# A change to a kernel

A Trainium2 kernel in raw Bass. Each change is traced through the code before it is run; then its result is given, and at the end why.

## The inputs

From the reference program:

~~~python
D_MODEL = 1024
BATCH = 1
SEQ = 512
DEPTH = 1
GRID_W = 64
CTX_LEN = 256
N_HEADS = 16
Q_RANK = 256
KV_RANK = 128
NOPE_DIM = 64
ROPE_DIM = 32
V_DIM = 64
ROPE_THETA = 10000.0
Q_BLOCK = 128
ATTN_SCALE = (NOPE_DIM + ROPE_DIM) ** -0.5
CONV_CH = D_MODEL
CONV_WIDTH = 31
CONV_HALF = CONV_WIDTH // 2
P_HEADS = 8
N_KEYS = 128
N_EXPERTS = N_KEYS * N_KEYS
P_DK = 256
P_TOPK = 16
P_CHUNK = 128
EPS = 1e-6
OFF_Q = 0
OFF_KV = Q_RANK
OFF_CONV = Q_RANK + KV_RANK + ROPE_DIM
OFF_GATE = OFF_CONV + 2 * CONV_CH
N_IN = OFF_GATE + 2 * D_MODEL
DEPTH_2 = 2
N_MIXERS = 2
N_A = (DEPTH_2 + 1) // 2
N_B = DEPTH_2 // 2
A_HEADS = 16
A_QK_DIM = 64
A_V_DIM = 64
A_KV_RANK = 256
IDX_HEADS = 8
IDX_DIM = 64
TOPK_MAX = 256
A_SPLITS = [A_HEADS * A_QK_DIM,
            A_HEADS * A_QK_DIM + A_KV_RANK,
            A_HEADS * A_QK_DIM + A_KV_RANK + IDX_HEADS * IDX_DIM,
            A_HEADS * A_QK_DIM + A_KV_RANK + IDX_HEADS * IDX_DIM + IDX_DIM]
A_IN = A_SPLITS[-1] + IDX_HEADS
def setup_inputs(seed=0):
    out = dict(first_inputs(seed))
    for name, value in second_inputs(seed + 1).items():
        if name != "x":
            out[name + "_2"] = value
    return out
def setup_inputs(seed=0):
    import zlib
    import numpy as np
    out = dict(_drawn_inputs(seed))
    spreads = {}
    factors = {'ctx': 3.555,
     'norm1_g': 5.769,
     'q_norm_g': 8.0,
     'kv_norm_g': 8.0,
     'conv_b': 6.969,
     'conv_ln_g': 5.741,
     'conv_ln_b': 8.0,
     'ada_b_2': 3.517,
     'a_kv_norm_2': 8.0,
     'b_subln_2': 8.0}
    for name, (base, spread) in spreads.items():
        noise = np.random.default_rng([zlib.crc32(name.encode()), seed]).standard_normal(out[name].shape)
        drawn = base * np.exp(spread * noise) if base else spread * noise
        out[name] = __import__('jax').numpy.asarray(drawn.astype(out[name].dtype))
    for name, factor in factors.items():
        out[name] = (out[name] * factor).astype(out[name].dtype)
    return out
~~~

## The kernel

This version passes the check below. Parts that the changes do not touch are left out, as marked.

~~~python
from contextlib import ExitStack
import numpy as np
import concourse.bass as bass
from concourse import mybir
F32 = mybir.dt.float32
F32R = mybir.dt.float32r
U32 = mybir.dt.uint32
ACT = mybir.ActivationFunctionType
ALU = mybir.AluOpType
AX = mybir.AxisListType
P = 128
D = 1024
KC = D // P
T = 512
TC = 256
TB = T // P
KEYS = T + TC
HEADS = 16
PAIRS = HEADS // 2
NOPE, ROPE, VD = 64, 32, 64
QK = NOPE + ROPE
# ... lines 22 to 29 stand in the diff
EPS1, EPS2 = 1e-6, 1e-5
NEG = -1e30
# ... lines 32 to 40 left out
RING = 4
# ... lines 42 to 45 left out
R_MLA = R_GATE + 4
R_WO = R_MLA + 2
R_PW = R_WO + 2
R_OUT = R_PW + 2
# ... lines 50 to 52 left out
R_UV = R_G + 9
R_DSA_IN = R_UV + 44
# ... lines 55 to 57 left out
R_DIFF = R_MLP1 + 16
# ... lines 59 to 61 left out
CHUNK_ROUNDS = NK // RING
# ... lines 63 to 65 left out
MODX_N = 32 + 96
# ... lines 67 to 76 left out
BIAS_Z = 640
# ... lines 78 to 82 left out
def build(nc, w_all, w_mods, w_modr, c_rows, x_t, ctx_t, pack, trig, sub_keys, rel_bias, bias_hot, b_lambda, out):
    gates_dram = nc.dram_tensor("gates_scratch", [16, P, T], F32).ap()
    peer_gate_dram = nc.dram_tensor("peer_gate_scratch", [16, P, P * 32], F32).ap()
    act_dram = nc.dram_tensor("act_scratch", [EARLY, P, RING, T], F32).ap()
    bias_row_dram = nc.dram_tensor("bias_row_scratch", [HEADS, P, BIAS_Z], F32)
    bias_rows = bias_row_dram.ap()
    with ExitStack() as ctx:
        def sem(name):
            return ctx.enter_context(nc.semaphore(name))
# ... lines 92 to 99 left out
        X = at(56, "X", [P, KC, T])
        RH = at(72, "RH", [P, KC, T], F32R)
        RL = at(88, "RL", [P, KC, T], F32R)
        sq = [at(104 + 2 * j, f"sq{j}", [P, T]) for j in range(2)]
        root = at(108, "root", [P, T])
        rinv = at(110, "rinv", [P, T])
        t_sb = [at(112 + 2 * j, f"t_sb{j}", [P, T]) for j in range(2)]
        f_sb = [at(116 + 2 * j, f"f_sb{j}", [P, T]) for j in range(2)]
        pk = at(120, "pk", [P, PACK])
        ident = at(122.5, "ident", [P, P])
        ones = at(123, "ones", [P, P])
        MOD = at(123.5, "MOD", [P, MOD_UP, 2])
        MODX = at(123.625, "MODX", [P, MODX_N])
        MOD2 = MODX[:, 32:MODX_N]
        gain = at(124.25, "gain", [P, 8, 2])
# ... lines 115 to 123 left out
        ypad = at(S, "ypad", [P, KC, T + 2 * HALF_W])
# ... lines 125 to 127 left out
        CKH = at(S + 31, "CKH", [P, KEYS], F32R)
# ... lines 129 to 141 left out
        Mg = at(S + 17, "Mg", [P, KC, T])
        gate_sb = at(S + 33, "gate_sb", [P, KC, T])
        VH = at(S + 49, "VH", [P, KC, T], F32R)
        VL = at(S + 65, "VL", [P, KC, T], F32R)
# ... lines 146 to 171 left out
        WH = [at(S + 32 + 8 * j, f"WH{j}", [P, RING, T], F32R) for j in range(2)]
        WL = [at(S + 48 + 8 * j, f"WL{j}", [P, RING, T], F32R) for j in range(2)]
        ge = [at(S + 64 + 2 * j, f"ge{j}", [P, T]) for j in range(RING)]
        wf = [at(S + 72 + 2 * j, f"wf{j}", [P, T]) for j in range(2)]
        KVH = at(S, "KVH", [P, 2, T], F32R)
# ... lines 177 to 201 left out
        Y2 = at(S + 64, "Y2", [P, KC, T])
        ps = ctx.enter_context(nc.psum_tensor("ps", [P, 8, T], F32))
        psf = ps[:].rearrange("p b t -> p (b t)")
        def bank(b, n=T):
            return psf[:, b * T:b * T + n]
        def col(name, k=0, n=1):
            c = _cols[name] + k
            return pk[:, c:c + n]
# ... lines 210 to 212 left out
        hi_done, lo_done, unit_done = sem("hi_done"), sem("lo_done"), sem("unit_done")
# ... lines 214 to 218 left out
        met = {n: sem(f"met_{n}") for n in ("pe", "act", "dve")}
        sq_done, sq_used, sums_done, root_done, rinv_done = (
            sem("sq_done"), sem("sq_used"), sem("sums_done"), sem("root_done"), sem("rinv_done"))
        norm_t, norm_f, norm_lo = sem("norm_t"), sem("norm_f"), sem("norm_lo")
        centred = sem("centred")
        x_made = sem("x_made")
# ... lines 225 to 230 left out
        s_done, max_done, exp_done, p_done, tp_done, tp_evac, pv_done, o_hi, o_lo = (
            sem("s_done"), sem("max_done"), sem("exp_done"), sem("p_done"), sem("tp_done"),
# ... lines 233 to 239 stand in the diff
        g_out = [sem(f"g_out{j}") for j in range(2)]
        gl_in = [sem(f"gl_in{j}") for j in range(2)]
# ... lines 242 to 244 left out
        w_done, wh_done, wl_done, acc_mm, acc_done = (
            sem("w_done"), sem("wh_done"), sem("wl_done"), sem("acc_mm"), sem("acc_done"))
# ... lines 247 to 254 left out
        out_done = sem("out_done")
# ... lines 256 to 265 left out
        def meet(e, who, tally):
            tally["meet"] += 1
            e.drain().then_inc(met[who], 1)
            for n in met:
                if n != who:
                    e.wait_ge(met[n], tally["meet"])
# ... lines 272 to 282 left out
        def hi_ahead(act, r, j):
            split_hi(act, *ahead(r, j))
        def lo_ahead(dve, r, j):
            split_lo(dve, *ahead(r, j))
        def product(slot, weight_tiles, out_ap, rhs_pairs, start=True, stop=True):
            last = None
            n = len(weight_tiles)
            for x, (k, (rh, rl)) in enumerate(zip(weight_tiles, rhs_pairs)):
                nc.tensor.matmul(out_ap, w_hi[slot][:, k, :], rh, start=start and x == 0, stop=False)
                nc.tensor.matmul(out_ap, w_hi[slot][:, k, :], rl, start=False, stop=False)
                last = nc.tensor.matmul(out_ap, w_lo[slot][:, k, :], rh, start=False,
                                        stop=stop and x == n - 1)
            return last
        def slab(h, l, lo=0, n=8):
            return [(h[:, k, :], l[:, k, :]) for k in range(lo, lo + n)]
# ... lines 298 to 303 stand in the diff
                                      start=(k == 0), stop=(k == 7))
            mm.then_inc(mod_used, 1)
        def act_squares(act, tl, src, n, w, ready=None):
            for k in range(n):
                if ready is not None:
                    ready(k)
                if tl["sq"] >= 2:
                    act.wait_ge(sq_used, tl["sq"] - 1)
# ... lines 312 to 325 stand in the diff
                act.wait_ge(rinv_done, tl["root"])
            nc.scalar.activation(root[:, 0:w], bank(b, w), ACT.Sqrt, bias=eps[:, e:e + 1],
                                 scale=1.0 / (n * P)).then_inc(root_done, 1)
            tl["root"] += 1
        def dve_rinv(dve, tl, w):
            tl["root"] += 1
# ... lines 332 to 357 stand in the diff
                    if tl["lo"] >= 2:
                        act.wait_ge(norm_lo, tl["lo"] - 1)
                    nc.scalar.activation(hi(k), t_sb[g % 2][:, 0:w], func, bias=b(k), scale=a(k))
                    nc.scalar.activation(f_sb[g % 2][:, 0:w], t_sb[g % 2][:, 0:w], func, bias=b(k),
                                         scale=a(k)).then_inc(norm_f, 1)
                    tl["lo"] += 1
                else:
                    nc.scalar.activation(dst(k), t_sb[g % 2][:, 0:w], func, bias=b(k),
                                         scale=a(k)).then_inc(norm_f, 1)
                tl["f"] += 1
                tl["t"] += 1
# ... lines 369 to 386 stand in the diff
            dve.drain()
        def act_centred(act, tl):
            def ready(k):
                tl["cen"] += 1
                act.wait_ge(centred, tl["cen"])
            return ready
        xk = lambda k: X[:, k, :]
        rhk = lambda k: RH[:, k, :]
        rlk = lambda k: RL[:, k, :]
        def pe_dense8(pe, r0, evac, pairs, tl=None):
            for n in range(8):
                if n >= 4:
                    pe.wait_ge(evac, n - 3)
                pe_unit(pe, r0 + n // 4, n % 4, n % 4, pairs).then_inc(unit_done, 1)
                if tl is not None and n >= 2:
                    pe_mean(pe, tl, xk, n - 2, made=True)
            if tl is not None:
                pe_mean(pe, tl, xk, 6, made=True)
                pe_mean(pe, tl, xk, 7, made=True)
        @block.sync
        def _(sp):
# ... lines 408 to 445 left out
            for u in range(3 * RING + 1):
                weights(R_DSA_IN + u // RING, u % RING)
# ... lines 448 to 451 left out
            for j in range(1, RING):
                weights(R_DSA_IN + 3, j)
# ... lines 454 to 462 stand in the diff
            g.memset(ones[:], 1.0)
            g.memset(ident[:], 0.0)
            g.memset(eps[:, 0:1], EPS1)
            g.memset(eps[:, 1:2], EPS2)
            g.memset(ypad[:], 0.0)
# ... lines 468 to 494 left out
            for b in range(1, TB):
                pool.wait_ge(ix_scored, b)
                blk = score[b][:, b * P:(b + 1) * P]
                g.affine_select(out=blk, in_=blk, compare_op=ALU.is_ge, fill=LOWEST, base=0,
# ... lines 499 to 505 stand in the diff
                            pool.wait_ge(att[a]["mx"], 8 * (p - 1))
                        src = bass.AP(bias_row_dram, (2 * p + m) * P * BIAS_Z + P - 1,
                                      [[BIAS_Z - 1, P], [1, T]])
                        pool.dma_start(Tb[2 * (p % 2) + m][:], src).then_inc(
# ... lines 510 to 513 left out
        def act_residual_norm(act, tl, r0, layer, which):
            for n in range(8):
# ... lines 516 to 523 stand in the diff
            if (layer, which) != (1, 1):
                act_affine(act, tl, KC, T, ACT.Identity, lambda k: gain[:, k, 0:1],
                           lambda k: shift[:, k:k + 1], hi=rhk)
# ... lines 527 to 534 stand in the diff
        def unit_count(a, p, x):
            r, j = unit_at(a, p, x)
            return RING * r + j + 1
        def act_attention(act, tl, a):
            sc, A = nc.scalar, att[a]
            turns = (8, 4)[a]
            def query_out(p):
                act.wait_ge(unit_done, unit_count(a, p, (0, 2)[a]))
                sc.activation(q2[p % 2][:], bank(7), ACT.Copy, scale=SCALE2).then_inc(A["q_ev"], 1)
            def key_out(p):
                act.wait_ge(A["k_mm"], p + 1) if a == 0 else act.wait_ge(unit_done, unit_count(a, p, 0))
                sc.activation(k2[p % 2][:], bank(2), ACT.Copy).then_inc(A["k_ev"], 1)
            def value_out(p):
                act.wait_ge(unit_done, unit_count(a, p, 1))
# ... lines 549 to 667 left out
                diff_out(PAIRS - 1)
# ... lines 669 to 675 stand in the diff
                    act.wait_ge(unit_done, RING * r + j + 1)
                    act.wait_ge(L["sq"], 16 * i + max(n - 1, 0))
                    sc.activation(t_sb[n % 2][:], bank(j), ACT.Relu).then_inc(L["free"], 1)
                    act.wait_ge(L["sq"], 16 * i + n + 1)
                    sc.activation(HH[:, n, :], f_sb[n % 2][:], ACT.Copy).then_inc(L["hh"], 1)
# ... lines 681 to 683 left out
        def _(act):
# ... lines 685 to 687 left out
            sc.activation(cvec[:].rearrange("p a b -> p (a b)"), col("c", 0, 32), ACT.Silu).then_inc(cvec_done, 1)
# ... lines 689 to 748 left out
            with act.Fori(0, 2) as i:
                for pp in range(4):
# ... lines 751 to 777 left out
                    act.wait_ge(pv_done, 2 * p + 2)
# ... lines 779 to 806 stand in the diff
                sc.activation(sc_sb[g][:].rearrange("p b k -> p (b k)"), bank(6 + g % 2),
                              ACT.Copy).then_inc(sc_evac, 1)
            def queries_out(i, r):
                for j in range(RING):
                    g = RING * i + j
                    hi_ahead(act, r, j)
                    act.wait_ge(unit_done, RING * r + j + 1)
# ... lines 814 to 906 left out
            act_gelus(R_UV + 3 * LATE - 4, CHUNK_ROUNDS - 1)
            for x in range(CHUNK_ROUNDS - 2 * LATE + 2):
                q, r = 2 * LATE - 1 + x, R_UV + 3 * LATE - 2 + x
                if q < CHUNK_ROUNDS:
# ... lines 911 to 922 stand in the diff
                hi_ahead(act, R_DSA_IN + n // 4, n % 4)
                act.wait_ge(unit_done, RING * R_DSA_IN + n + 1)
                dst = kvT[:, n, :] if n < 2 else iqT[:, n - 2, :] if n < 6 else ikT[:] if n == 6 else None
                if dst is not None:
                    sc.activation(dst, bank(n), ACT.Copy).then_inc(ix_evac, 1)
# ... lines 928 to 933 left out
            act_affine(act, tl, 2, T, ACT.Identity, lambda k: col("a_kv_norm", k), lambda k: 0.0,
                       hi=lambda k: KVH[:, k, :])
# ... lines 936 to 1067 left out
        def dve_residual_norm(dve, tl, r0, layer, which, evac):
            v = nc.vector
            g0 = 48 * layer + 16
            v.tensor_scalar(gain[:, :, 1], MOD2[:, g0:g0 + 8], 1.0, None, ALU.add)
            dve.drain()
            for n in range(8):
                lo_ahead(dve, r0 + n // 4, n % 4)
                dve.wait_ge(unit_done, RING * r0 + n + 1)
                v.tensor_scalar(f_sb[0][:], bank(n % 4), gain[:, n, 1:2], None, ALU.mult).then_inc(evac, 1)
                dve.drain()
                v.scalar_tensor_tensor(X[:, n, :], X[:, n, :], ALPHA, f_sb[0][:], ALU.mult,
                                       ALU.add).then_inc(x_made, 1)
                dve.drain()
            dve_post(dve, tl, layer, which)
# ... lines 1082 to 1090 stand in the diff
                g = gain[:, :, 0]
                v.tensor_scalar(g, MOD2[:, s0 + 8:s0 + 16], 1.0, None, ALU.add)
                dve.drain()
                v.tensor_tensor(shift[:], g, col("ln_b", c, 8), ALU.mult)
# ... lines 1095 to 1113 stand in the diff
                dve.drain()
                for k in range(KC):
                    v.tensor_scalar(X[:, k, :], X[:, k, :], col("ln_b", c + k),
                                    ALPHA if which == 0 else 1.0, ALU.add, ALU.mult)
        def dve_attention(dve, tl, a):
# ... lines 1119 to 1211 left out
            else:
                diff_rinv(PAIRS - 1)
                dve.drain()
                diff_scaled(PAIRS - 1)
# ... lines 1216 to 1228 stand in the diff
                    dve.wait_ge(L["hh"], 16 * i + n + 1)
                    v.tensor_tensor(HL[:, n, :], f_sb[n % 2][:], HH[:, n, :].bitcast(F32),
                                    ALU.subtract).then_inc(L["hl"], 1)
                for n in range(16):
                    lo_ahead(dve, r0 + i * 8 + 4 + n // 4, n % 4)
# ... lines 1234 to 1240 stand in the diff
            tl = Tally()
            v = nc.vector
# ... lines 1243 to 1274 left out
            def taps(c, lo, hi):
                for t in range(lo, min(hi, CONV_W)):
                    w = pk[:, bass.ds(c * CONV_W + (_cols["conv_w"] + t), 1)]
                    y = ypad[:, c, t:t + T]
                    acc = f_sb[t % 2]
                    if t == 0:
                        dve.wait_ge(tap_done, 32 * c)
                        ins = v.tensor_scalar(acc[:], y, w, pk[:, bass.ds(c + _cols["conv_b"], 1)],
# ... lines 1283 to 1323 left out
            with dve.Fori(0, 2) as i:
                for pp in range(4):
# ... lines 1326 to 1352 left out
                    for n in range(8):
# ... lines 1354 to 1359 left out
                        if n % 2:
                            x = 4 * pp + n // 2
                            dve_mod(dve, x % 2, i * 8 + (x // 2 + 1), MODX[:, bass.ds(i * 16 + x, 1)])
                    normalised(7)
                    if pp == 3:
                        low_part(p)
                        store_conv(i + 6)
# ... lines 1367 to 1402 stand in the diff
            for c in range(2, RING):
                lo_ahead(dve, R_UP + 4, c)
            iob = iota[:].unsqueeze(1).to_broadcast([P, 8, P])
            with dve.Fori(0, 8) as i:
# ... lines 1407 to 1571 left out
                    down_last(r, q)
# ... lines 1573 to 1586 stand in the diff
            v.memset(relb[BUCKETS:BUCKETS + 1, :], NEG).then_inc(relb_made, 1)
            for n in range(8):
                in_lo(R_DSA_IN + n // 4, n % 4)
            dve.drain()
            v.tensor_tensor(MOD2[:, 48:96], MOD2[:, 48:96], col("ada_b", 48, 48), ALU.add)
            dve_rinv(dve, tl, T)
# ... lines 1593 to 1631 left out
            v.tensor_reduce(lam[:, 0:2], ss[0][:, 0:128].rearrange("p (a b) -> p a b", a=2), AX.X,
                            ALU.add).then_inc(lam_exp, 1)
            dve.wait_ge(lam_exp, 2)
            v.tensor_tensor(lam[:, 4:5], lam[:, 2:3], lam[:, 3:4], ALU.subtract)
            v.tensor_scalar(lam[:, 5:6], col("b_subln"), 1.0 - LAM_INIT, None, ALU.mult)
            dve.drain()
            v.tensor_scalar(lam[:, 4:5], lam[:, 4:5], LAM_INIT, None, ALU.add)
            dve.drain()
            dve_attention(dve, tl, 1)
            meet(dve, "dve", tl)
# ... lines 1642 to 1660 stand in the diff
                if lo + n == 8:
                    ins.then_inc(unit_done, 1)
            def latent_keys(p):
# ... lines 1664 to 1666 left out
                pe.wait_ge(lo_done, RING * r + j + 1)
                product(j, (0, 1), bank(2), kv).then_inc(A["k_mm"], 1)
            def latent_values(p):
                r, j = unit_at(a, p, 1)
                product(j, (2, 3), bank(3), kv).then_inc(unit_done, 1)
# ... lines 1672 to 1679 left out
            def flip(p):
                pe.wait_ge(A["v_ev"], p + 1)
                pe.wait_ge(A["k_ev"], p + 1)
                for c in range(TB):
                    ins = nc.tensor.transpose(bank(2)[:, c * P:(c + 1) * P],
# ... lines 1685 to 1696 left out
            def turn(p, x):
                b = x % 4
                src = P2[x % 4] if a == 0 else P2[2 * x % 4]
# ... lines 1700 to 1702 left out
                for c in range(b + 1):
                    ins = nc.tensor.transpose(bank(4 + x % 2)[:, c * P:(c + 1) * P],
# ... lines 1705 to 1800 left out
            else:
# ... lines 1802 to 1811 stand in the diff
                    if g == 0:
# ... lines 1813 to 1818 stand in the diff
            mm = nc.tensor.matmul
# ... lines 1820 to 1830 left out
            main = slab(RH, RL)
# ... lines 1832 to 1862 left out
            with pe.Fori(0, 2) as i:
                for pp in range(4):
# ... lines 1865 to 1891 left out
                    def turn(n):
# ... lines 1893 to 1897 left out
                        for c in range(6):
                            ins = nc.tensor.transpose(bank(4, KEYS)[:, c * P:(c + 1) * P],
                                                      Pm[n % 3][:, c * P:(c + 1) * P], ident[:])
                        ins.then_inc(tp_done, 1)
                    def values(m):
# ... lines 1903 to 1905 left out
                        for c in range(6):
                            ins = mm(ps[VD * m:VD * m + VD, 6, :], Vk[:, c, VD * m:VD * m + VD],
                                     PT[:, c, :], start=(c == 0), stop=(c == 5))
                        ins.then_inc(pv_done, 1)
# ... lines 1910 to 1919 left out
                    if pp < 3:
# ... lines 1921 to 1938 stand in the diff
                if g >= 2:
                    pe.wait_ge(sc_evac, g - 1)
                for b in range(TB):
                    ins = mm(bank(6 + g % 2)[:, b * P:(b + 1) * P], qs[g % 2][:, b * P:(b + 1) * P],
                             SK[:, g, :], start=True, stop=True)
                ins.then_inc(sc_done, 1)
            def queries(i, r):
                for j in range(RING):
# ... lines 1947 to 1953 stand in the diff
                pe.wait_ge(up_free, RING * n + c + 1)
                pe_unit(pe, r, c, c, main).then_inc(unit_done, 1)
# ... lines 1956 to 1958 left out
            def down(r, par, q):
                for h in range(2):
                    pe.wait_ge(wl_done, RING * q + 2 * h + 2)
                    pe.wait_ge(lo_done, RING * r + 2 * h + 2)
                    for d in range(8):
                        x = 8 * h + d
                        if x >= 4:
                            pe.wait_ge(acc_done, 16 * q + x - 3)
                        else:
                            pe.wait_ge(acc_done, 16 * q)
                        for c in (2 * h, 2 * h + 1):
                            ins = product(c, (d,), bank(4 + d % 4), [(WH[par][:, c, :], WL[par][:, c, :])],
# ... lines 1971 to 1988 left out
            for m in range(3):
                for b in range(TB):
                    ins = nc.tensor.transpose(bank(4 + m)[:, b * P:(b + 1) * P],
# ... lines 1992 to 1996 left out
            with pe.Fori(0, 8) as i:
                for s in range(16):
                    pe.wait_ge(hot_done, 8 * i + s // 2 + 1)
                    pe.wait_ge(g_evac, 16 * i + max(s - 3, 0))
                    for x in range(4):
                        k = 4 * (s % 2) + x
                        ins = mm(bank(4 + s % 4)[:, x * P:(x + 1) * P], A1[s // 2 % 4][:, k, :],
                                 B1[s // 2 % 4][:, k, :], start=True, stop=True)
                    ins.then_inc(g_mm, 1)
# ... lines 2006 to 2013 left out
            with pe.Fori(1, LATE - 1) as m:
                down(m * 3 + (R_UV + 1), 0, 2 * m)
                up(m * 3 + (R_UV + 2), m + (EARLY + 1))
# ... lines 2017 to 2027 stand in the diff
                ins = nc.tensor.transpose(bank(5)[:, b * IDX_H:(b + 1) * IDX_H],
                                          iwT[0:IDX_H, b * P:(b + 1) * P], ident[0:IDX_H, 0:IDX_H])
            ins.then_inc(iw_tp, 1)
            pe.wait_ge(bias_tables, 32)
            pe.wait_ge(relb_made, 1)
            mm(ps[0:HEADS, 6, :], relb[:], hotz[:, 0:T], start=True, stop=True)
# ... lines 2034 to 2036 left out
            for b in range(1, TB):
                for h in range(IDX_H):
# ... lines 2039 to 2042 left out
                    mm(bank(n % 4, (b + 1) * P), iqT[o:o + 64, h // 2, b * P:(b + 1) * P],
                       ikT[o:o + 64, 0:(b + 1) * P], start=True, stop=True).then_inc(ix_mm, 1)
            meet(pe, "pe", tl)
# ... lines 2046 to 2060 stand in the diff
    r = np.repeat(np.arange(rows), GRID_W)
    c = np.tile(np.arange(GRID_W), rows)
# ... lines 2063 to 2169 left out
~~~

## The check

Each version is built for the chip and then run in the instruction-level simulator with its race detector on. The run must end, and the outputs must be finite and agree with the reference within bounds. A version can fail by a data race, a semaphore race, a deadlock, NaN or inf, wrong values, a read of memory that it has not written, or a refusal by the build. The simulator fills memory that was never written with NaN and refuses most reads of bytes that still belong to an earlier tile.

## Change 1, to the kernel above

~~~diff
--- before.py
+++ after.py
@@ -22,8 +22,7 @@
 CONV_W = 31
 HALF_W = CONV_W // 2
 PEER_H, TOPK, NK = 8, 16, 128
-MEET_G = 10
-MEETS = 24
+NORM_TILES = 78
 IDX_H = 8
 SEL = 128
 FF = 4096
@@ -233,7 +232,8 @@
             sem("tp_evac"), sem("pv_done"), sem("o_hi"), sem("o_lo"))
         tap_done = sem("tap_done")
         wo_evac, pw_evac, out_evac, m_hi = sem("wo_evac"), sem("pw_evac"), sem("out_evac"), sem("m_hi")
-        gate_in = sem("gate_in")
+        m_lo = sem("m_lo")
+        gate_in, gate_in2 = sem("gate_in"), sem("gate_in2")
         q_ready, sc_done, sc_evac = sem("q_ready"), sem("sc_done"), sem("sc_evac")
         z_ready, z_exp = sem("z_ready"), sem("z_exp")
         e_tp, hot_done, g_mm, g_evac = sem("e_tp"), sem("hot_done"), sem("g_mm"), sem("g_evac")
@@ -298,6 +298,13 @@
         def pe_unit(pe, r, j, b, pairs, start=True, stop=True):
             pe.wait_ge(lo_done, RING * r + j + 1)
             return product(j, range(8), bank(b), pairs, start, stop)
+        def pe_fresh(pe, tl, r, j, b, pairs):
+            pe.wait_ge(lo_done, RING * r + j + 1)
+            for k in range(8):
+                tl["lo"] += 1
+                pe.wait_ge(norm_lo, tl["lo"])
+                ins = product(j, (k,), bank(b), pairs[k:k + 1], start=(k == 0), stop=(k == 7))
+            return ins
         def pe_mod(pe, out_ap, tile):
             for k in range(8):
                 mm = nc.tensor.matmul(out_ap, tile[:, k, :], cvec[:, k, 0:2],
@@ -312,14 +319,17 @@
                 nc.scalar.activation(sq[tl["sq"] % 2][:, 0:w], src(k), ACT.Square).then_inc(sq_done, 1)
                 tl["sq"] += 1
         def pe_sums(pe, tl, n, w, b=4):
-            if tl["root"]:
-                pe.wait_ge(root_done, tl["root"])
-            tl["root"] += 1
             for k in range(n):
-                pe.wait_ge(sq_done, tl["sq"] + 1)
-                nc.tensor.matmul(bank(b, w), ones[:], sq[tl["sq"] % 2][:, 0:w], start=(k == 0),
-                                 stop=(k == n - 1)).then_inc(sq_used, 1)
-                tl["sq"] += 1
+                pe_sum(pe, tl, k, n, w, b)
+        def pe_sum(pe, tl, k, n, w, b=4):
+            if k == 0:
+                if tl["root"]:
+                    pe.wait_ge(root_done, tl["root"])
+                tl["root"] += 1
+            pe.wait_ge(sq_done, tl["sq"] + 1)
+            nc.tensor.matmul(bank(b, w), ones[:], sq[tl["sq"] % 2][:, 0:w], start=(k == 0),
+                             stop=(k == n - 1)).then_inc(sq_used, 1)
+            tl["sq"] += 1
         def act_root(act, tl, n, w, e, b=4):
             act.wait_ge(sq_used, tl["sq"])
             if tl["root"]:
@@ -332,26 +342,26 @@
             dve.wait_ge(root_done, tl["root"])
             nc.vector.reciprocal(rinv[:, 0:w], root[:, 0:w]).then_inc(rinv_done, 1)
             dve.drain()
+        def dve_scale(dve, tl, src, k, w):
+            g = tl["t"]
+            if g >= 2:
+                dve.wait_ge(norm_f, g - 1)
+            nc.vector.tensor_tensor(t_sb[g % 2][:, 0:w], src(k), rinv[:, 0:w], ALU.mult).then_inc(norm_t, 1)
+            tl["t"] += 1
+        def dve_low(dve, tl, hi, lo, k, w):
+            dve.wait_ge(norm_f, tl["f"] + 1)
+            nc.vector.tensor_tensor(lo(k), f_sb[tl["f"] % 2][:, 0:w], hi(k).bitcast(F32),
+                                    ALU.subtract).then_inc(norm_lo, 1)
+            tl["f"] += 1
         def dve_scaled(dve, tl, src, n, w, hi=None, lo=None):
-            def low(k):
-                dve.wait_ge(norm_f, tl["f"] + k + 1)
-                nc.vector.tensor_tensor(lo(k), f_sb[(tl["f"] + k) % 2][:, 0:w], hi(k).bitcast(F32),
-                                        ALU.subtract).then_inc(norm_lo, 1)
             for k in range(n):
-                g = tl["f"] + k
-                if g >= 2:
-                    dve.wait_ge(norm_f, g - 1)
-                nc.vector.tensor_tensor(t_sb[g % 2][:, 0:w], src(k), rinv[:, 0:w],
-                                        ALU.mult).then_inc(norm_t, 1)
+                dve_scale(dve, tl, src, k, w)
                 if hi is not None and k:
-                    low(k - 1)
+                    dve_low(dve, tl, hi, lo, k - 1, w)
             if hi is not None:
-                low(n - 1)
-                tl["lo"] += n
-            tl["f"] += n
-            tl["t"] += n
-        def act_affine(act, tl, n, w, func, a, b, hi=None, dst=None):
-            for k in range(n):
+                dve_low(dve, tl, hi, lo, n - 1, w)
+        def act_affine(act, tl, n, w, func, a, b, hi=None, dst=None, k0=0):
+            for k in range(k0, k0 + n):
                 g = tl["f"]
                 act.wait_ge(norm_t, tl["t"] + 1)
                 if hi is not None:
@@ -369,18 +379,18 @@
         def pe_means(pe, tl, src):
             for k in range(KC):
                 pe_mean(pe, tl, src, k)
-        def pe_mean(pe, tl, src, k, made=False):
+        def pe_mean(pe, tl, src, k, made=False, b=5):
             if made:
                 tl["made"] += 1
                 pe.wait_ge(x_made, tl["made"])
-            mm = nc.tensor.matmul(bank(5), ones[:], src(k), start=(k == 0), stop=(k == KC - 1))
+            mm = nc.tensor.matmul(bank(b), ones[:], src(k), start=(k == 0), stop=(k == KC - 1))
             if k == KC - 1:
                 mm.then_inc(sums_done, 1)
                 tl["mean"] += 1
-        def dve_centre(dve, tl, src):
+        def dve_centre(dve, tl, src, b=5):
             tl["mean"] += 1
             dve.wait_ge(sums_done, tl["mean"])
-            nc.vector.tensor_scalar(rinv[:], bank(5), 1.0 / D, None, ALU.mult)
+            nc.vector.tensor_scalar(rinv[:], bank(b), 1.0 / D, None, ALU.mult)
             dve.drain()
             for k in range(KC):
                 nc.vector.tensor_tensor(src(k), src(k), rinv[:], ALU.subtract).then_inc(centred, 1)
@@ -454,9 +464,10 @@
             with sp.Fori(R_DSA_IN + 4, ROUNDS + 1) as r:
                 for j in range(RING):
                     weights(r, j)
-            sp.wait_ge(met["act"], MEETS)
-            sp.dma_start(out, X[:]).then_inc(out_done, 16)
-            sp.wait_ge(out_done, 16)
+            for k in range(KC):
+                sp.wait_ge(norm_f, NORM_TILES - KC + k + 1)
+                sp.dma_start(out[:, k, :], X[:, k, :]).then_inc(out_done, 16)
+            sp.wait_ge(out_done, 16 * KC)
         @block.gpsimd
         def _(pool):
             g = nc.gpsimd
@@ -499,7 +510,8 @@
                                 pattern=[[-1, P]], channel_multiplier=1).then_inc(ix_masked, 1)
             pool.wait_ge(bias_out, 16)
             for a in range(2):
-                pool.wait_ge(met["dve"], (MEET_G + 4, MEET_G + 9)[a])
+                if a:
+                    pool.wait_ge(unit_done, RING * R_DIFF)
                 for p in range(PAIRS):
                     for m in range(2):
                         if p >= 2:
@@ -516,8 +528,6 @@
                 hi_ahead(act, r0 + n // 4, n % 4)
             act_post(act, tl, layer, which)
         def act_post(act, tl, layer, which):
-            sc = nc.scalar
-            meet(act, "act", tl)
             act_squares(act, tl, xk, KC, T, act_centred(act, tl))
             act_root(act, tl, KC, T, 1)
             c = (layer * 2 + which) * 8
@@ -527,8 +537,6 @@
             else:
                 act_affine(act, tl, KC, T, ACT.Identity, lambda k: col("ln_g", c + k),
                            lambda k: col("ln_b", c + k), dst=xk)
-                act.drain()
-            meet(act, "act", tl)
         def unit_at(a, p, x):
             u = (2, 3)[a] * p + x
             return (R_DSA, R_DIFF)[a] + u // RING, u % RING
@@ -669,7 +677,7 @@
         def act_mlp(act, tl, a, r0):
             sc, L = nc.scalar, mlp[a]
             act.drain().then_inc(L["free"], RING)
-            with act.Fori(0, 2) as i:
+            for i in range(2):
                 for n in range(16):
                     r, j = r0 + i * 8 + n // 4, n % 4
                     hi_ahead(act, r, j)
@@ -779,28 +787,41 @@
                     sc.activation(RH[:, p, :], bank(6), ACT.Copy).then_inc(o_hi, 1)
             meet(act, "act", tl)
             act.dma_start(gate_sb[:], gates_dram[0:8].rearrange("k p t -> p k t")).then_inc(gate_in, 16)
-            for n in range(8):
-                hi_ahead(act, R_WO + n // 4, n % 4)
-            act_squares(act, tl, lambda k: ypad[:, k, 0:T], KC, T, act_centred(act, tl))
+            yk = lambda k: ypad[:, k, 0:T]
+            centred_y = act_centred(act, tl)
+            def swish(k):
+                act_affine(act, tl, 2, T, ACT.Silu, lambda k: col("conv_ln_g", k),
+                           lambda k: col("conv_ln_b", k), hi=lambda k: VH[:, k, :], k0=k)
+            hi_ahead(act, R_WO, 0)
+            act_squares(act, tl, lambda k: yk(k), 4, T, centred_y)
+            hi_ahead(act, R_WO, 1)
+            act_squares(act, tl, lambda k: yk(k + 4), 4, T, centred_y)
+            hi_ahead(act, R_WO, 2)
             act_root(act, tl, KC, T, 0)
+            hi_ahead(act, R_WO, 3)
+            swish(0)
+            hi_ahead(act, R_WO + 1, 0)
+            swish(2)
+            act.wait_ge(wo_evac, 4)
+            act.dma_start(gate_sb[:, 0:4], gates_dram[8:12].rearrange("k p t -> p k t")).then_inc(gate_in, 16)
+            hi_ahead(act, R_WO + 1, 1)
+            swish(4)
+            hi_ahead(act, R_WO + 1, 2)
+            swish(6)
+            hi_ahead(act, R_WO + 1, 3)
             act.wait_ge(wo_evac, 8)
-            act.dma_start(gate_sb[:], gates_dram[8:16].rearrange("k p t -> p k t")).then_inc(gate_in, 16)
-            act_affine(act, tl, KC, T, ACT.Silu, lambda k: col("conv_ln_g", k),
-                       lambda k: col("conv_ln_b", k), hi=lambda k: VH[:, k, :])
-            meet(act, "act", tl)
+            act.dma_start(gate_sb[:, 4:8], gates_dram[12:16].rearrange("k p t -> p k t")).then_inc(gate_in2, 16)
             for n in range(8):
                 hi_ahead(act, R_PW + n // 4, n % 4)
                 act.wait_ge(pw_evac, n + 1)
                 sc.activation(RH[:, n, :], Mg[:, n, :], ACT.Copy).then_inc(m_hi, 1)
-            meet(act, "act", tl)
             for n in range(8):
                 hi_ahead(act, R_OUT + n // 4, n % 4)
-            meet(act, "act", tl)
-            act_squares(act, tl, xk, KC, T)
+                act.wait_ge(out_evac, n + 1)
+                act_squares(act, tl, lambda k: X[:, n, :], 1, T)
             act_root(act, tl, KC, T, 0)
             act_affine(act, tl, KC, T, ACT.Identity, lambda k: gain[:, k, 0:1],
                        lambda k: MODX[:, 8 + k:9 + k], hi=rhk)
-            meet(act, "act", tl)
             act.dma_start(SK[:], sub_keys).then_inc(keys_in, 16)
             def scores_out(g):
                 act.wait_ge(sc_done, g + 1)
@@ -911,12 +932,12 @@
                     act_down(r, [(q, q % 2, 0), (q, q % 2, 1)], [(q, q % 2, 2), (q, q % 2, 3)])
                 else:
                     act_down(r, [], [])
-            meet(act, "act", tl)
-            act_squares(act, tl, xk, KC, T)
+            for k in range(KC):
+                act.wait_ge(x_made, k + 1)
+                act_squares(act, tl, lambda x: X[:, k, :], 1, T)
             act_root(act, tl, KC, T, 0)
             act_affine(act, tl, KC, T, ACT.Identity, lambda k: gain[:, k, 0:1],
                        lambda k: MOD2[:, k:k + 1], hi=rhk)
-            meet(act, "act", tl)
             act.dma_start(hotz[:], bias_hot).then_inc(bias_tables, 16)
             act.dma_start(relb[0:BUCKETS, :], rel_bias).then_inc(bias_tables, 16)
             for n in range(8):
@@ -1082,9 +1103,6 @@
         def dve_post(dve, tl, layer, which):
             v = nc.vector
             last = (layer, which) == (1, 1)
-            if which == 1:
-                g0 = 48 * layer + 40
-                v.tensor_scalar(gain[:, :, 1], MOD2[:, g0:g0 + 8], 1.0, None, ALU.add)
             c = (layer * 2 + which) * 8
             if not last:
                 s0 = 48 * layer + 24 if which == 0 else 48
@@ -1095,19 +1113,13 @@
                 dve.drain()
                 v.tensor_tensor(g, g, col("ln_g", c, 8), ALU.mult)
                 v.tensor_tensor(shift[:], shift[:], MOD2[:, s0:s0 + 8], ALU.add)
-            meet(dve, "dve", tl)
-            if which == 1:
-                for k in range(KC):
-                    v.scalar_tensor_tensor(X[:, k, :], Y2[:, k, :], gain[:, k, 1:2], X[:, k, :],
-                                           ALU.mult, ALU.add).then_inc(x_made, 1)
-            dve_centre(dve, tl, xk)
+                dve.drain()
+            dve_centre(dve, tl, xk, 5 if which == 0 else 0)
             dve_rinv(dve, tl, T)
             if last:
                 dve_scaled(dve, tl, xk, KC, T)
             else:
                 dve_scaled(dve, tl, xk, KC, T, rhk, rlk)
-            meet(dve, "dve", tl)
-            if not last:
                 for k in range(KC):
                     v.scalar_tensor_tensor(X[:, k, :], X[:, k, :], col("ln_g", c + k), rinv[:],
                                            ALU.mult, ALU.mult)
@@ -1216,13 +1228,14 @@
                 diff_low(PAIRS - 1)
         def dve_mlp(dve, tl, a, r0):
             v, L = nc.vector, mlp[a]
-            v.memset(Y2[:], 0.0)
+            g0 = 48 * a + 40
+            v.tensor_scalar(gain[:, :, 1], MOD2[:, g0:g0 + 8], 1.0, None, ALU.add)
             dve.drain()
-            with dve.Fori(0, 2) as i:
+            for i in range(2):
                 for n in range(16):
                     lo_ahead(dve, r0 + i * 8 + n // 4, n % 4)
                     dve.wait_ge(L["free"], RING + 16 * i + n + 1)
-                    if n >= 2:
+                    if 16 * i + n >= 2:
                         dve.wait_ge(L["hh"], 16 * i + n - 1)
                     v.tensor_tensor(f_sb[n % 2][:], t_sb[n % 2][:], t_sb[n % 2][:],
                                     ALU.mult).then_inc(L["sq"], 1)
@@ -1234,7 +1247,13 @@
                     if n % 2:
                         d = n // 2
                         dve.wait_ge(unit_done, RING * (r0 + i * 8 + 4 + n // 4) + n % 4 + 1)
-                        v.tensor_tensor(Y2[:, d, :], Y2[:, d, :], bank(4 + d % 4), ALU.add).then_inc(L["acc"], 1)
+                        if i == 0:
+                            v.tensor_copy(Y2[:, d, :], bank(4 + d % 4)).then_inc(L["acc"], 1)
+                        else:
+                            v.tensor_tensor(Y2[:, d, :], Y2[:, d, :], bank(4 + d % 4), ALU.add).then_inc(L["acc"], 1)
+                            dve.drain()
+                            v.scalar_tensor_tensor(X[:, d, :], Y2[:, d, :], gain[:, d, 1:2], X[:, d, :],
+                                                   ALU.mult, ALU.add).then_inc(x_made, 1)
             dve.drain()
         @block.vector
         def _(dve):
@@ -1367,36 +1386,48 @@
             dve.drain()
             v.tensor_tensor(MODX[:, 0:MLA_MODS], MODX[:, 0:MLA_MODS], col("b_mod", MOD_UP, MLA_MODS), ALU.add)
             meet(dve, "dve", tl)
+            yk = lambda k: ypad[:, k, 0:T]
+            vhk = lambda k: VH[:, k, :]
+            vlk = lambda k: VL[:, k, :]
+            dve_centre(dve, tl, yk)
             dve.wait_ge(gate_in, 16)
             for n in range(8):
                 lo_ahead(dve, R_WO + n // 4, n % 4)
                 dve.wait_ge(unit_done, RING * R_WO + n + 1)
                 v.tensor_tensor(Mg[:, n, :], bank(n % 4), gate_sb[:, n, :], ALU.mult).then_inc(wo_evac, 1)
-            yk = lambda k: ypad[:, k, 0:T]
-            dve_centre(dve, tl, yk)
-            dve_rinv(dve, tl, T)
-            dve_scaled(dve, tl, yk, KC, T, lambda k: VH[:, k, :], lambda k: VL[:, k, :])
-            meet(dve, "dve", tl)
-            dve.wait_ge(gate_in, 32)
+                if n == 2:
+                    dve_rinv(dve, tl, T)
+                    dve_scale(dve, tl, yk, 0, T)
+                if 3 <= n < 7:
+                    for k in (2 * n - 5, 2 * n - 4):
+                        if k < KC:
+                            dve_scale(dve, tl, yk, k, T)
+                        dve_low(dve, tl, vhk, vlk, k - 1, T)
+            def merged_low(n):
+                dve.wait_ge(m_hi, n + 1)
+                v.tensor_tensor(RL[:, n, :], Mg[:, n, :], RH[:, n, :].bitcast(F32),
+                                ALU.subtract).then_inc(m_lo, 1)
             for n in range(8):
+                if n == 0:
+                    dve.wait_ge(gate_in, 32)
+                if n == 4:
+                    dve.wait_ge(gate_in2, 16)
                 lo_ahead(dve, R_PW + n // 4, n % 4)
                 dve.wait_ge(unit_done, RING * R_PW + n + 1)
                 v.tensor_tensor(f_sb[0][:], bank(n % 4), gate_sb[:, n, :], ALU.mult)
                 dve.drain()
                 v.tensor_tensor(Mg[:, n, :], Mg[:, n, :], f_sb[0][:], ALU.add).then_inc(pw_evac, 1)
-                dve.wait_ge(m_hi, n + 1)
-                v.tensor_tensor(RL[:, n, :], Mg[:, n, :], RH[:, n, :].bitcast(F32), ALU.subtract)
-            meet(dve, "dve", tl)
+                if n:
+                    merged_low(n - 1)
+            merged_low(7)
+            v.scalar_tensor_tensor(gain[:, :, 0], MODX[:, 16:24], 1.0, col("norm2_g", 0, 8), ALU.add, ALU.mult)
             for n in range(8):
                 lo_ahead(dve, R_OUT + n // 4, n % 4)
                 dve.wait_ge(unit_done, RING * R_OUT + n + 1)
                 v.scalar_tensor_tensor(X[:, n, :], bank(n % 4), MODX[:, n:n + 1], X[:, n, :],
                                        ALU.mult, ALU.add).then_inc(out_evac, 1)
-            v.scalar_tensor_tensor(gain[:, :, 0], MODX[:, 16:24], 1.0, col("norm2_g", 0, 8), ALU.add, ALU.mult)
-            meet(dve, "dve", tl)
             dve_rinv(dve, tl, T)
             dve_scaled(dve, tl, xk, KC, T, rhk, rlk)
-            meet(dve, "dve", tl)
             dve_retrieve(dve, tl)
             meet(dve, "dve", tl)
             dve.wait_ge(e_tp, 4)
@@ -1573,14 +1604,13 @@
             dve.drain()
             for k in range(KC):
                 v.scalar_tensor_tensor(X[:, k, :], Y[:, k, :], MODX[:, 24 + k:25 + k], X[:, k, :],
-                                       ALU.mult, ALU.add)
+                                       ALU.mult, ALU.add).then_inc(x_made, 1)
             v.tensor_tensor(MOD2[:, 0:48], MOD2[:, 0:48], col("ada_b", 0, 48), ALU.add)
             dve.drain()
             v.scalar_tensor_tensor(gain[:, :, 0], MOD2[:, 8:16], 1.0, col("final_g", 0, 8), ALU.add, ALU.mult)
-            meet(dve, "dve", tl)
+            dve.drain()
             dve_rinv(dve, tl, T)
             dve_scaled(dve, tl, xk, KC, T, rhk, rlk)
-            meet(dve, "dve", tl)
             for k in range(KC):
                 v.scalar_tensor_tensor(X[:, k, :], X[:, k, :], col("final_g", k), rinv[:],
                                        ALU.mult, ALU.mult)
@@ -1642,19 +1672,16 @@
             dve_residual_norm(dve, tl, R_BWO, 1, 0, bwo_evac)
             dve_mlp(dve, tl, 1, R_MLP2)
             dve_post(dve, tl, 1, 1)
-        def pe_post(pe, tl, layer, which):
-            meet(pe, "pe", tl)
-            if which == 1:
-                for k in range(KC):
-                    pe_mean(pe, tl, xk, k, made=True)
-            pe_sums(pe, tl, KC, T)
-            meet(pe, "pe", tl)
         def pe_attention(pe, tl, a):
             A, mm = att[a], nc.tensor.matmul
             turns, main = (8, 4)[a], slab(RH, RL)
             kv = slab(KVH, KVL, 0, 2)
             def part(p, x, b, lo, n):
                 r, j = unit_at(a, p, x)
+                if a == 1 and p == 0 and x == 0:
+                    if lo == 0:
+                        pe_fresh(pe, tl, r, j, b, main).then_inc(unit_done, 1)
+                    return
                 if lo == 0:
                     pe.wait_ge(lo_done, RING * r + j + 1)
                 ins = product(j, range(lo, lo + n), bank(b), main[lo:lo + n], start=(lo == 0), stop=(lo + n == 8))
@@ -1802,10 +1829,13 @@
                 diff_sums(PAIRS - 1)
         def pe_mlp(pe, tl, a, r0):
             L, main = mlp[a], slab(RH, RL)
-            with pe.Fori(0, 2) as i:
+            for i in range(2):
                 for n in range(16):
                     pe.wait_ge(L["free"], 16 * i + n + 1)
-                    pe_unit(pe, r0 + i * 8 + n // 4, n % 4, n % 4, main).then_inc(unit_done, 1)
+                    if i == 0 and n == 0:
+                        pe_fresh(pe, tl, r0, 0, 0, main).then_inc(unit_done, 1)
+                    else:
+                        pe_unit(pe, r0 + i * 8 + n // 4, n % 4, n % 4, main).then_inc(unit_done, 1)
                 for n in range(16):
                     d, g = n // 2, n % 2
                     pe.wait_ge(L["hl"], 16 * i + 16) if n == 0 else None
@@ -1813,6 +1843,9 @@
                         pe.wait_ge(L["acc"], 8 * i + max(d - 3, 0))
                     pe_unit(pe, r0 + i * 8 + 4 + n // 4, n % 4, 4 + d % 4, slab(HH, HL, 8 * g),
                             start=(g == 0), stop=(g == 1)).then_inc(unit_done, 1)
+                    if i == 1 and g == 1 and d:
+                        pe_mean(pe, tl, xk, d - 1, made=True, b=0)
+            pe_mean(pe, tl, xk, KC - 1, made=True, b=0)
         @block.tensor
         def _(pe):
             tl = Tally()
@@ -1921,18 +1954,40 @@
                         first_queries(i, pp + 1)
                     values(1)
             meet(pe, "pe", tl)
-            pe_dense8(pe, R_WO, wo_evac, main)
-            pe.wait_ge(wo_evac, 8)
-            yk = lambda k: ypad[:, k, 0:T]
-            pe_means(pe, tl, yk)
-            pe_sums(pe, tl, KC, T)
-            meet(pe, "pe", tl)
-            pe_dense8(pe, R_PW, pw_evac, slab(VH, VL))
-            meet(pe, "pe", tl)
-            pe_dense8(pe, R_OUT, out_evac, main)
-            meet(pe, "pe", tl)
-            pe_sums(pe, tl, KC, T)
-            meet(pe, "pe", tl)
+            tl["lo"] += KC + KC + 4
+            pe_means(pe, tl, lambda k: ypad[:, k, 0:T])
+            for n in range(8):
+                if n >= 4:
+                    pe.wait_ge(wo_evac, n - 3)
+                pe_unit(pe, R_WO + n // 4, n % 4, n % 4, main).then_inc(unit_done, 1)
+                if n in (1, 2):
+                    for k in range(4 * n - 4, 4 * n):
+                        pe_sum(pe, tl, k, KC, T)
+            for n in range(8):
+                if n < 4:
+                    pe.wait_ge(wo_evac, n + 5)
+                else:
+                    pe.wait_ge(pw_evac, n - 3)
+                if n == 0:
+                    pe_fresh(pe, tl, R_PW, 0, 0, slab(VH, VL)).then_inc(unit_done, 1)
+                else:
+                    pe_unit(pe, R_PW + n // 4, n % 4, n % 4, slab(VH, VL)).then_inc(unit_done, 1)
+            pe.wait_ge(lo_done, RING * R_OUT + 1)
+            pe.wait_ge(pw_evac, 5)
+            for k in range(8):
+                pe.wait_ge(m_lo, k + 1)
+                ins = product(0, (k,), bank(0), main[k:k + 1], start=(k == 0), stop=(k == 7))
+            ins.then_inc(unit_done, 1)
+            for n in range(1, 8):
+                if n < 4:
+                    pe.wait_ge(pw_evac, n + 5)
+                else:
+                    pe.wait_ge(out_evac, n - 3)
+                pe_unit(pe, R_OUT + n // 4, n % 4, n % 4, main).then_inc(unit_done, 1)
+                if n >= 2:
+                    pe_sum(pe, tl, n - 2, KC, T)
+            for k in (6, 7):
+                pe_sum(pe, tl, k, KC, T)
             pe.wait_ge(keys_in, 16)
             def scores_of(g):
                 pe.wait_ge(q_ready, g + 1)
@@ -1947,7 +2002,11 @@
                     g = RING * i + j
                     if g >= 2:
                         pe.wait_ge(q_ready, g - 1)
-                    pe_unit(pe, r, j, 4 + g % 2, main).then_inc(unit_done, 1)
+                    if g == 0:
+                        pe.wait_ge(root_done, tl["root"])
+                        pe_fresh(pe, tl, r, j, 4, main).then_inc(unit_done, 1)
+                    else:
+                        pe_unit(pe, r, j, 4 + g % 2, main).then_inc(unit_done, 1)
                     if g:
                         scores_of(g - 1)
             def up_one(r, n, c):
@@ -2017,11 +2076,15 @@
                 down(m * 3 + (R_UV + 3), 1, 2 * m + 1)
             for x in range(CHUNK_ROUNDS - 2 * LATE + 2):
                 down(R_UV + 3 * LATE - 2 + x, x % 2, 2 * LATE - 2 + x)
-            meet(pe, "pe", tl)
+            pe.wait_ge(acc_done, 16 * CHUNK_ROUNDS)
+            tl["made"] += KC
             pe_sums(pe, tl, KC, T)
-            meet(pe, "pe", tl)
-            for n in range(8):
+            pe_fresh(pe, tl, R_DSA_IN, 0, 0, main).then_inc(unit_done, 1)
+            for n in range(1, 8):
+                if n == 4:
+                    pe.wait_ge(root_done, tl["root"])
                 pe_unit(pe, R_DSA_IN + n // 4, n % 4, n, main).then_inc(unit_done, 1)
+            tl["lo"] += 2
             pe.wait_ge(ix_evac, 8)
             pe_sums(pe, tl, 2, T)
             for b in range(TB):
@@ -2046,15 +2109,15 @@
             pe_attention(pe, tl, 0)
             meet(pe, "pe", tl)
             pe_dense8(pe, R_AWO, awo_evac, slab(OH, OL), tl)
-            pe_post(pe, tl, 0, 0)
+            pe_sums(pe, tl, KC, T)
             pe_mlp(pe, tl, 0, R_MLP1)
-            pe_post(pe, tl, 0, 1)
+            pe_sums(pe, tl, KC, T)
             pe_attention(pe, tl, 1)
             meet(pe, "pe", tl)
             pe_dense8(pe, R_BWO, bwo_evac, slab(OH, OL), tl)
-            pe_post(pe, tl, 1, 0)
+            pe_sums(pe, tl, KC, T)
             pe_mlp(pe, tl, 1, R_MLP2)
-            pe_post(pe, tl, 1, 1)
+            pe_sums(pe, tl, KC, T)
     return nc
 def rope_tables():
     rows = T // GRID_W
~~~

### Trace

1. Hunks in order.
- `MEET_G`, `MEETS` go; `NORM_TILES = 78` comes.
- Semaphores `m_lo`, `gate_in2` are new.
- `pe_fresh` waits `norm_lo` per k. `pe_sums` is split into `pe_sum`; `dve_scaled` into `dve_scale` and `dve_low`; `act_affine` gains `k0`; the mean gains a bank `b`.
- SP stores `X` in eight pieces on `norm_f`.
- Pool drops its meet waits before writing `Tb`.
- `act_post`, `dve_post`, `pe_post` lose their meets; the MLP loops become static, and the residual add moves into the MLP.
- The conv, WO, PW, OUT, norm2 and final-norm phases lose meets and interleave (banks 0-5, `gate_sb`, `VH/VL`, `RH/RL`, `X`).
- PE units that follow a norm use `pe_fresh`.

2. Does `NORM_TILES` agree with the `norm_f` increments? Printed: conv 8, norm2 8, final 8, `a_kv_norm` 2, four posts 32, total 58. That leaves 20 earlier ones, and PE opens with `tl["lo"] += KC + KC + 4`, also 20, which suits x 8, ctx 8 and four rank tiles. SP's first wait is 71, its last 78. Tile 71 is `X[:, 0, :]` of the last post, written by the activation that carries `norm_f`. `out_done` is waited only at 128, the full sum of eight DMAs. The Trainium skill (DMA page) makes only full counts meaningful, and this is one.

3. PE's `norm_lo` account: 20, then PW fresh 21-28, query fresh 29-36, DSA fresh 37-44, `+= 2` gives 46, MLP0 fresh 47-54, DIFF fresh 55-62, MLP1 fresh 63-70. DVE emits low tiles in that order, and the last post emits none. Each `dve_low` follows `norm_f`, which follows the `hi(k)` write on ACT, so `RH` and `RL` are both complete at each wait.

4. `pe_fresh` accumulation: `start=(k == 0)`, `stop=(k == 7)`, with three matmuls per k. The group opens once. In PSUM the start clears only its own bank, and other open groups sit in other banks: bank 4 for sums, bank 0 for the MLP mean against 4-7.

5. Can the conv phase deadlock? PE: means into bank 5, then WO units 0, 1, sums 0-3, unit 2, sums 4-7. ACT: `hi_ahead(R_WO,0)`, squares 0-3, where square 2 waits for one `sq_used`. PE reaches that after unit 1, whose weights come from a split one unit or more ahead. The body of `ahead` is left out. At distance one, `hi_ahead(R_WO,0)` already covers unit 1; at distance four it needs unit 0 done. Neither blocks. Root needs sums 4-7, after unit 2.

6. DVE in the same loop: n=2 does `dve_rinv` and scale 0; n=3 does scale 1, low 0, scale 2, low 1; n=4 does 3, low 2, 4, low 3; n=6 does scale 7, low 6, low 7. ACT's `swish(0)` needs scales 0 and 1, available by n=3. `hi_ahead(R_WO+1,1)` follows `swish(2)` and `wo_evac` 4, both reachable before DVE's n=5. `swish(6)` needs scale 7, made at n=6, and low 6 needs tile 6, whose scale was made at n=5. Tile 7 needs norm_lo through tile 5, also done. The chain advances.

7. `gate_sb` reuse: halves are overwritten after `wo_evac` 4 and 8, when their reads have ended. DVE waits `gate_in` 32 for n<4 and `gate_in2` 16 for n≥4. The second `gate_in` DMA cannot be issued before DVE passed 16, because `wo_evac` 4 follows that wait. No mixed fill of one count.

8. Space overlap in this phase: `ypad` is 8·542·4 = 17344 bytes, under 17 KiB; `Mg` ends at S+33, `gate_sb` at S+49, `VH` at S+65. The early `VH` write collides with nothing printed.

9. PW and OUT banks. PW n<4 waits `wo_evac` n+5; OUT unit 0 waits `pw_evac` 5, units 1-3 wait 6-8, the rest wait `out_evac`. `RH[:, n]` is overwritten only after `pw_evac` n+1, which follows every WO unit in PE's program order. OUT unit 0 waits `m_lo` up to 8, covering every later unit. Squares follow `out_evac` n+1; sum n-2 follows unit n; square n waits only for sum n-2. Bank 4 is guarded by `root_done` in `pe_sum` at k=0, and the query unit into bank 4 waits `root_done` too.

10. Norm2 overwrites `RH` on ACT: `act_root` waits all `sq_used`, issued after OUT unit 7, and PE matmuls complete in program order. The `SK` DMA follows the same chain through `norm_t`, so PE's reads of `VH/VL` and DVE's of `gate_sb` are past.

11. Final norm: `x_made` gains eight here; ACT waits k+1 and PE adds `KC`, so the later `made` counts start at 9. PE waits `acc_done` 16·32 = 512 before using bank 4, and `root_done` before unit n=4 writes it. `gain` is written, drained, then read by ACT after `norm_t`.

12. MLP i=1: `Y2` add, drain, then the `X` update with `x_made`. PE's mean for d-1 waits that count. Bank 0 was last read by ReLU before `hl` reached 32, which PE waited. `dve_centre` reads bank 0 after `sums_done`. At i=0 `tensor_copy` writes `Y2` first, so dropping the memset leaves no unwritten read. `gain[:, :, 1]` is written and drained at the MLP's start.

13. Sums after the MLP use bank 4. Is DVE done reading it? Each square waits `centred`, after all DVE accumulation. The first DIFF unit cannot overwrite anything the norm reads, since it waits `norm_lo`. `part` returns early for its other pieces, and `unit_done` comes once from `pe_fresh`.

14. Cross-layer `t_sb/f_sb`: ACT's ReLU follows its own drain; DVE's `f_sb` write follows `L["free"]` 5 and its last `dve_low`. The added `hh` wait at i=1, n=0 and 1 only tightens.

15. Pool's `Tb`. For a=0 there remain `ix_scored` up to 3 and `bias_out`; for a=1 `unit_done` at RING·R_DIFF. The latter ends PE's reads of HH and HL, but DVE may still use `Y2[:, 7, :]` at S+64..80. The address of `Tb` is left out, so an overlap there, or with index scratch for a=0, cannot be decided. Old readers of `Tb` in attention 0 are long past.

16. Hidden uses of absolute `met` counts cannot be excluded either; both printed ones were replaced.

17. Weighing: no printed line yields a failure. The riskiest new access is Pool's early `Tb` DMA, ordered for a=1 by `pool.wait_ge(unit_done, RING * R_DIFF)`; if it failed, a data race would be met first. The forecast is a pass.

Verdict before the run: it passes the check (chance of passing: 71 in 100).

### Result

The version passed the check. It also gave the right result on a Trainium2 chip.

## Why change 1 passed

A near version failed with a semaphore race:

~~~text
SemaphoreRace: Activation (I-1658) increments semaphore 163:gate_in from 32 to 48 and is not ordered after DVE (I-7621)'s wait for it >= 32, which can be met by Activation (I-1631) (incremented it to 32) and also by this update: on hardware the wait may pass after either.
~~~

From that version to this one:

~~~diff
--- before.py
+++ after.py
@@ -234,5 +234,5 @@
         wo_evac, pw_evac, out_evac, m_hi = sem("wo_evac"), sem("pw_evac"), sem("out_evac"), sem("m_hi")
         m_lo = sem("m_lo")
-        gate_in = sem("gate_in")
+        gate_in, gate_in2 = sem("gate_in"), sem("gate_in2")
         q_ready, sc_done, sc_evac = sem("q_ready"), sem("sc_done"), sem("sc_evac")
         z_ready, z_exp = sem("z_ready"), sem("z_exp")
@@ -811,5 +811,5 @@
             hi_ahead(act, R_WO + 1, 3)
             act.wait_ge(wo_evac, 8)
-            act.dma_start(gate_sb[:, 4:8], gates_dram[12:16].rearrange("k p t -> p k t")).then_inc(gate_in, 16)
+            act.dma_start(gate_sb[:, 4:8], gates_dram[12:16].rearrange("k p t -> p k t")).then_inc(gate_in2, 16)
             for n in range(8):
                 hi_ahead(act, R_PW + n // 4, n % 4)
@@ -1409,6 +1409,8 @@
                                 ALU.subtract).then_inc(m_lo, 1)
             for n in range(8):
-                if n % 4 == 0:
-                    dve.wait_ge(gate_in, 32 + 4 * n)
+                if n == 0:
+                    dve.wait_ge(gate_in, 32)
+                if n == 4:
+                    dve.wait_ge(gate_in2, 16)
                 lo_ahead(dve, R_PW + n // 4, n % 4)
                 dve.wait_ge(unit_done, RING * R_PW + n + 1)
~~~

The place that broke in the near version was the gate reload. ACT sends three gate DMAs into `gate_sb`: the full tile, then `gate_sb[:, 0:4]` after `wo_evac` 4, then `gate_sb[:, 4:8]` after `wo_evac` 8. In the near version all three incremented `gate_in`.

DVE gives `wo_evac` 8 inside the WO loop, before it waits for 32 in the PW loop. So the third DMA may be in flight while that wait stands, and its increments could help bring the count to 32. The message says this: the update from 32 to 48 "is not ordered after" DVE's wait for >= 32. The ids carry no source line, but the counts name the pair: with three DMAs of 16 on `gate_in`, the second brings it to 32 and the third to 48.

Here the third DMA has `gate_in2`, and DVE waits 32 at n == 0 and `gate_in2` 16 at n == 4. On `gate_in`, the second DMA cannot mix with the first: DVE passes `dve.wait_ge(gate_in, 16)` before any `wo_evac`, and ACT issues that DMA only after `wo_evac` 4.

The rule comes from the message. The Trainium skill's DMA page agrees: two DMAs in flight on one semaphore can fill a count early, so each in-flight slot needs its own. Whether the near version reads stale gates on a chip: not run.

The trace in hindsight. The forecast was right. Step 7 comes nearest to the fault: it shows that the first two `gate_in` DMAs cannot mix. It lists the `gate_in2` wait but does not test what the third DMA would do to the wait for 32, and that is the race the near version had.

Step 15 is false in one place: "`Y2[:, 7, :]` at S+64..80" is the range of all of `Y2`; slice 7 occupies S+78..80.

Step 5 guessed at the body of `ahead`. Steps 15 and 16 left open the address of `Tb` and hidden uses of absolute `met` counts; the check found no fault from either, and the chip run gave the right result. Step 17 ranked `Tb` as riskiest, while the near version's run shows a fault at the gate semaphore.

To carry over. When a reload is split into several DMAs counted on one semaphore, check for each wait whether the next DMA can be issued before that wait has passed; if it can, and is not ordered after the completion of the DMAs that the wait counts either, give it such an order, make the wait take the full sum or, as here, give it its own semaphore.
